# A change to a kernel

A Trainium2 kernel in Tile. Each change is traced through the code before it is run; then its result is given, and at the end why.

## The inputs

From the reference program:

~~~python
D_MODEL = 1024
BATCH = 1
SEQ = 256
DEPTH = 2
N_BRANCH = 4
BRANCH_W = D_MODEL // 4
POOL_WINDOWS = (2, 4, 8, 16)
POOL_GW = BRANCH_W // len(POOL_WINDOWS)
CONV_W = 3
DA_HEADS = 4
DA_HEAD_DIM = BRANCH_W // (2 * DA_HEADS)
DA_V_DIM = 2 * DA_HEAD_DIM
ROPE_THETA = 10000.0
Q_BLOCK = 128
SG_CHUNK = 128
SG_GROUPS = 4
SG_GW = BRANCH_W // SG_GROUPS
N_GROUPS = 4
EXPERTS_PER_GROUP = 4
N_EXPERTS = N_GROUPS * EXPERTS_PER_GROUP
TOP_K = 2
EXPERT_HIDDEN = 256
IN_COLS = BRANCH_W + 3 * BRANCH_W + 3 * BRANCH_W + 2 * BRANCH_W + N_BRANCH * D_MODEL
LN_EPS = 1e-5
NEG_INF = -1e30
DEEPNORM_ALPHA = (2 * DEPTH) ** 0.25
DEEPNORM_BETA = (8 * DEPTH) ** -0.25
kernel_name = 'hybrid_gated_pool_conv_diffattn_sgmlp_hmoe'
_drawn_inputs = setup_inputs
def setup_inputs(seed: int = 0) -> dict:
    key = jax.random.key(seed)
    ks = jax.random.split(key, 32)
    f32 = jnp.float32
    L = DEPTH
    def nrm(k, shape, scale):
        return jax.random.normal(k, shape, f32) * scale
    return {
        'x': nrm(ks[0], (BATCH, SEQ, D_MODEL), 1.0),
        'w_in': nrm(ks[1], (L, D_MODEL, IN_COLS), D_MODEL ** -0.5),
        'pool_w': nrm(ks[2], (L, len(POOL_WINDOWS), POOL_GW, POOL_GW), POOL_GW ** -0.5),
        'pool_scale': 1.0 + nrm(ks[3], (L, BRANCH_W), 0.02),
        'conv_w': nrm(ks[4], (L, CONV_W, BRANCH_W), CONV_W ** -0.5),
        'lam_q1': nrm(ks[5], (L, DA_HEAD_DIM), 0.1),
        'lam_k1': nrm(ks[6], (L, DA_HEAD_DIM), 0.1),
        'lam_q2': nrm(ks[7], (L, DA_HEAD_DIM), 0.1),
        'lam_k2': nrm(ks[8], (L, DA_HEAD_DIM), 0.1),
        'subln_g': 1.0 + nrm(ks[9], (L, DA_V_DIM), 0.02),
        'sg_ln_g': 1.0 + nrm(ks[10], (L, BRANCH_W), 0.02),
        'sg_ln_b': nrm(ks[11], (L, BRANCH_W), 0.02),
        'sg_w': nrm(ks[12], (L, SG_GROUPS, SG_CHUNK, SG_CHUNK), SG_CHUNK ** -0.5),
        'sg_b': 1.0 + nrm(ks[13], (L, SG_GROUPS, SG_CHUNK), 0.02),
        'w_branch': nrm(ks[14], (L, N_BRANCH, BRANCH_W, D_MODEL), BRANCH_W ** -0.5),
        'w_o': nrm(ks[15], (L, D_MODEL, D_MODEL), D_MODEL ** -0.5 * DEEPNORM_BETA),
        'ln1_g': 1.0 + nrm(ks[16], (L, D_MODEL), 0.02),
        'ln1_b': nrm(ks[17], (L, D_MODEL), 0.02),
        'w_rg': nrm(ks[18], (L, D_MODEL, N_GROUPS), D_MODEL ** -0.5),
        'b_rg': nrm(ks[19], (L, N_GROUPS), 0.01),
        'w_re': nrm(ks[20], (L, N_GROUPS, D_MODEL, EXPERTS_PER_GROUP), D_MODEL ** -0.5),
        'b_re': nrm(ks[21], (L, N_GROUPS, EXPERTS_PER_GROUP), 0.01),
        'w_gate': nrm(ks[22], (L, N_EXPERTS, D_MODEL, EXPERT_HIDDEN), D_MODEL ** -0.5),
        'w_up': nrm(ks[23], (L, N_EXPERTS, D_MODEL, EXPERT_HIDDEN), D_MODEL ** -0.5),
        'w_down': nrm(ks[24], (L, N_EXPERTS, EXPERT_HIDDEN, D_MODEL), EXPERT_HIDDEN ** -0.5 * DEEPNORM_BETA),
        'ln2_g': 1.0 + nrm(ks[25], (L, D_MODEL), 0.02),
        'ln2_b': nrm(ks[26], (L, D_MODEL), 0.02),
    }
def setup_inputs(seed=0):
    import zlib
    import numpy as np
    out = dict(_drawn_inputs(seed))
    spreads = {}
    factors = {'pool_scale': 8.0,
     'lam_q1': 3.562,
     'lam_k1': 3.184,
     'lam_q2': 3.397,
     'lam_k2': 6.155,
     'subln_g': 7.321,
     'sg_ln_g': 31.405,
     'sg_ln_b': 29.984,
     'sg_b': 21.436,
     'b_rg': 6.313,
     'b_re': 25.624}
    for name, (base, spread) in spreads.items():
        noise = np.random.default_rng([zlib.crc32(name.encode()), seed]).standard_normal(out[name].shape)
        drawn = base * np.exp(spread * noise) if base else spread * noise
        out[name] = __import__('jax').numpy.asarray(drawn.astype(out[name].dtype))
    for name, factor in factors.items():
        out[name] = (out[name] * factor).astype(out[name].dtype)
    return out
~~~

## The kernel

This version passes the check below. Parts that the changes do not touch are left out, as marked.

~~~python
import math
from contextlib import ExitStack, nullcontext
import numpy as np
import concourse.bass as bass
import concourse.tile as tile
from concourse import mybir
from concourse._compat import with_exitstack
F32 = mybir.dt.float32
F32R = mybir.dt.float32r
BF16 = mybir.dt.bfloat16
I32 = mybir.dt.int32
AF = mybir.ActivationFunctionType
OP = mybir.AluOpType
AX = mybir.AxisListType
L = 2
S = 256
D = 1024
P = 128
KD = D // P
ALPHA = (2 * L) ** 0.25
EPS = 1e-5
NU = 81
SCALE = 32 ** -0.5
# ... lines 24 to 37 stand in the diff
B_N = 916
def unit_names():
    n = [("p", c) for c in ("u", "vv", "v", "q", "k", "pool", "gb", "gc", "h")]
    for half in range(2):
        for bi, br in enumerate((0, 1, 3, 2)):
            n += [("t", br, half, 0), ("t", br, half, 1)]
            if bi % 2 == 0:
                n.append(("b", br, {0: 1, 3: 2}[br], half))
    n += [("o", kh, half) for kh in range(2) for half in range(2)]
    n += [("g", e, kh) if kh < 2 else ("d", e) for e in range(NE) for kh in range(3)]
    return n
@with_exitstack
def trunk(ctx: ExitStack, tc: tile.TileContext, x, xT, wu, rows, brow, lnp, cst, ut, out):
    nc = tc.nc
    V, A, G, T = nc.vector, nc.scalar, nc.gpsimd, nc.tensor
    dp = ctx.enter_context(tc.tile_pool(name="dp", bufs=1, space=bass.MemoryType.DRAM))
    x2d = dp.tile([P, 2, D], F32, name="x2d")
    cp = ctx.enter_context(tc.tile_pool(name="cp", bufs=1))
    raw_p = ctx.enter_context(tc.tile_pool(name="raw", bufs=RAW))
    sp_p = ctx.enter_context(tc.tile_pool(name="sp", bufs=SPL))
    mp = ctx.enter_context(tc.tile_pool(name="mp", bufs=1))
    big = ctx.enter_context(tc.tile_pool(name="big", bufs=1))
    sm = ctx.enter_context(tc.tile_pool(name="sm", bufs=2))
# ... lines 61 to 64 left out
    def nm(s):
        uid[0] += 1
        return f"{s}{uid[0]}"
    def f32(ap):
        return ap.bitcast(F32)
    def split(src, hi, lo, eng=V):
        A.copy(hi, src)
        eng.tensor_tensor(lo, src, f32(hi), op=OP.subtract)
    def psum():
        return ps_mm.tile([P, 512], F32, tag="mm", name=nm("mm"))
    def psumd():
        return ps_dn.tile([P, 512], F32, tag="dn", name=nm("dn"))
    def psum2():
        return [psumd(), psumd()]
    def psums():
        return ps_sm.tile([P, 512], F32, tag="sm", name=nm("ps"))
    class Unit:
        def __init__(self, l, i, pieces=1, raw=None):
            self.raw = raw if raw is not None else raw_p.tile([P, 2048], F32, tag="raw", name=nm("raw"))
            for q in range(pieces):
                c = slice(q * 2048 // pieces, (q + 1) * 2048 // pieces)
# ... lines 86 to 88 left out
        def quarter(self, q):
            if q % 2 == 0:
                hl = sp_p.tile([P, 2, 1024], F32R, tag="sp", name=nm("sp"))
                self.parts[q // 2] = (hl[:, 0], hl[:, 1])
            c = slice(q % 2 * 512, q % 2 * 512 + 512)
            split(self.raw[:, q * 512:(q + 1) * 512], *(h[:, c] for h in self.parts[q // 2]))
        def half(self, q, eng=None):
            if q not in self.parts:
                eng = eng or (G if q in self.pool else V)
                hl = sp_p.tile([P, 2, 1024], F32R, tag="sp", name=nm("sp"))
                hi, lo = hl[:, 0], hl[:, 1]
                split(self.raw[:, q * 1024:(q + 1) * 1024], hi, lo, eng)
# ... lines 101 to 106 left out
    def begin():
        xr = raw_p.tile([P, 2048], F32, tag="raw", name=nm("xr"))
        thi = big.tile([P, KD, S], F32R, tag="thi", name=nm("thi"))
        tlo = big.tile([P, KD, S], F32R, tag="tlo", name=nm("tlo"))
        u = Unit(0, 0, 0)
        for q in range(4):
            c = slice(q * 512, (q + 1) * 512)
            k = slice(q * 2, q * 2 + 2)
            nc.sync.dma_start(xr[:, c], xT[:, c])
            nc.sync.dma_start(u.raw[:, c], wu[0][:, c])
            split(xr[:, c].rearrange("p (k t) -> p k t", t=S), thi[:, k, :], tlo[:, k, :])
# ... lines 118 to 121 left out
    pw_ = psumd()
    for _ in range(WARM):
        T.matmul(pw_, warm[:, :P], warm, start=True, stop=True)
    u_, *first = begin()
    early = [u_, Unit(0, 1, 2), Unit(0, 2), Unit(0, 3)]
    cs = cp.tile([P, C_N], F32, name="cs")
    utb = cp.tile([P, 2, P], BF16, name="utb")
    with tc.issue_after(early[3].load.ins):
        nc.sync.dma_start(cs, cst)
        nc.sync.dma_start(utb, ut)
    oneb = cp.tile([P, P], BF16, name="oneb")
    G.memset(oneb, 1.0)
    onef = cp.tile([P, P], F32, name="onef")
    G.memset(onef, 1.0)
    cos = cs[:, C_COS:C_COS + 256]
    sin = cs[:, C_SIN:C_SIN + 256]
    rc = cs[:, C_RC:C_RC + 32].rearrange("p (j t) -> p j t", j=2)
# ... lines 139 to 144 stand in the diff
    maskb = utb[:, 1, :]
    idr = cp.tile([P, P], F32R, name="idr")
    G.tensor_copy(idr, ident)
    def rstd_of(var, n, tag):
        v = sm.tile([P, n], F32, tag=tag + "v", name=nm("v"))
        V.tensor_scalar(v, var, EPS, None, op0=OP.add)
        y = sm.tile([P, n], F32, tag=tag + "y", name=nm("y"))
        V.tensor_scalar(y.bitcast(I32), v.bitcast(I32), -0.5, 1597463007.0, op0=OP.mult, op1=OP.add)
        hv = sm.tile([P, n], F32, tag=tag + "hv", name=nm("hv"))
        V.tensor_scalar(hv, v, -0.5, None, op0=OP.mult)
        for _ in range(3):
            a = sm.tile([P, n], F32, tag=tag + "a", name=nm("a"))
# ... lines 157 to 161 left out
            y2 = sm.tile([P, n], F32, tag=tag + "y2", name=nm("y2"))
            V.scalar_tensor_tensor(y2, a, 1.5, y, op0=OP.add, op1=OP.mult)
            y = y2
        return y
    def three(ps, pairs, first=True, last=True):
        n = len(pairs) * 3
        i = 0
        for ah, al, bh, bl in pairs:
            for a, b in ((ah, bh), (al, bh), (ah, bl)):
                T.matmul(ps, a, b, start=(first and i == 0), stop=(last and i == n - 1))
                i += 1
    def stats(src, tag, w):
        st = sm.tile([P, len(src), 6], F32, tag=tag + "st", name=nm("st"))
        for i, s_ in enumerate(src):
            V.bn_stats(st[:, i, :], s_)
        mv = sm.tile([P, 2], F32, tag=tag + "mv", name=nm("mv"))
        V.bn_aggr(mv, st)
        return mv, rstd_of(mv[:, 1:2], 1, tag)
    def manual():
        return tc.manual_schedule(engines={mybir.EngineType.PE, mybir.EngineType.Activation, mybir.EngineType.DVE})
    HS = [slice(0, 512), slice(512, 1024)]
# ... lines 183 to 188 left out
    def tr4(src, t, half, ks=range(4)):
        tp = psums()
        for k in ks:
            T.transpose(tp[:, k * P:(k + 1) * P], src[:, t, (half * 4 + k) * P:(half * 4 + k + 1) * P], ident)
        return tp.rearrange("p (k c) -> p k c", k=4)[:, ks[0]:ks[-1] + 1, :]
    def row_to_channels(src, dst, t, half, ks=range(4)):
        A.copy(dst[:, half * 4 + ks[0]:half * 4 + ks[-1] + 1, t * P:(t + 1) * P], tr4(src, t, half, ks))
    def row_to_parts(src, hi, lo, t, half):
        d = (slice(None), slice(half * 4, half * 4 + 4), slice(t * P, (t + 1) * P))
        split(tr4(src, t, half), hi[d], lo[d])
    class Norm:
        def __init__(self, st, mv=None):
            t_ = lambda s_, w=1: sm.tile([P, w], F32, tag="ln" + s_, name=nm("n" + s_))
# ... lines 202 to 206 left out
            V.tensor_scalar(self.v, self.mv[:, 1:2], EPS, None, op0=OP.add)
            V.tensor_scalar(self.y.bitcast(I32), self.v.bitcast(I32), -0.5, 1597463007.0, op0=OP.mult, op1=OP.add)
# ... lines 209 to 211 left out
        def newton(self):
            V.scalar_tensor_tensor(self.a, self.y, self.hv[:, 0:1], self.y, op0=OP.mult, op1=OP.mult)
            V.scalar_tensor_tensor(self.y, self.a, 1.5, self.y, op0=OP.add, op1=OP.mult)
# ... lines 215 to 217 left out
        def offset(self):
            self.nmr = sm.tile([P, 1], F32, tag="lnnmr", name=nm("nmr"))
            V.tensor_tensor(self.nmr, self.nmu, self.y, op=OP.mult)
        def scale(self, xs, g, src):
            return V.scalar_tensor_tensor(xs, src, self.mv[:, 0:1], g, op0=OP.subtract, op1=OP.mult)
        def shift(self, xs, b):
            return V.scalar_tensor_tensor(xs, xs, self.y[:, 0:1], b, op0=OP.mult, op1=OP.add)
    class Router:
        def __init__(self, nrm, sw, lg, t):
            self.nrm, self.sw, self.lg, self.t = nrm, sw, lg, t
        def new(self, s_, shape, dt=F32):
            return sm.tile([P] + shape, dt, tag="r" + s_, name=nm("r" + s_))
        def first(self, s_, src, w):
# ... lines 231 to 234 left out
            V.tensor_tensor(c, src, m[:, :, None].to_broadcast([P, w, 4]), op=OP.is_equal)
# ... lines 236 to 315 left out
    def expert_act(ps, gate, si=None):
        si = si or act_tile()
# ... lines 318 to 320 left out
    def parts_of(ps, yy=None):
        yy = parts_tile() if yy is None else yy
        split(ps, yy[:, 0], yy[:, 1])
        return yy
    def tail(l, x_in, mhi, mlo, rw, wg, sw, unit, last):
        tks = [slice(0, P), slice(P, 2 * P)]
        x1 = big.tile([P, 2, D], F32, tag="xtok", name=nm("x1"))
        nc.sync.dma_start(x1, x_in)
        gb1 = load_norm(l, 0)
        rT = big.tile([P, KD, S], F32, tag="acc", name=nm("rT"))
# ... lines 331 to 341 left out
        at = {f_: i for i, f_ in enumerate(feed)}
# ... lines 343 to 355 left out
                        r = big.tile([P, 2048], F32, tag="acc", name=nm("w1"))
                    else:
                        r = None if (i if i < 8 else i - FIRST) % CYCLE in range(RAW) else sp_p.tile([P, 2048], F32, tag="sp", name=nm("wr"))
                    us.append(Unit(l, FIRST_E + 3 * feed[i][0] + feed[i][1], raw=r))
        two = []
# ... lines 361 to 364 left out
        def out_part(t, kh, half):
            three(po[t][half], [(mhi[:, 4 * kh + k, tks[t]], mlo[:, 4 * kh + k, tks[t]], *wo[kh, half][k]) for k in range(4)],
                  first=(kh == 0), last=(kh == 1))
# ... lines 368 to 373 left out
        def res(t, half, st, qs=(0, 1)):
            c = slice(half * 512 + qs[0] * 256, half * 512 + qs[-1] * 256 + 256)
            ps = po[t][half] if len(qs) == 2 else quarter[qs[0]]
# ... lines 377 to 379 left out
        def parts(t, half, n_):
            xs = x1[:, t, HS[half]]
# ... lines 382 to 396 left out
        def slots(t, e0, n):
            V.tensor_tensor(Q[t][:, e0:e0 + n, :], iota[:, None, :CAP].to_broadcast([P, n, CAP]),
                            rts[t].s16[:, e0:e0 + n, None].to_broadcast([P, n, CAP]), op=OP.is_equal)
        xg = [None, None]
        pgs = {}
        def gather(c, k, t):
            if xg[c] is None:
                xg[c] = mp.tile([P, KD, 512], F32, tag="T16b" if c == 0 else "T16a", name=nm("xg"))
            if t == 0:
                pgs[k] = psumd() if c or k in (4, 6) else psums() if k == 5 else psum()
# ... lines 407 to 409 left out
        def gathered(c, k):
            g_, b_ = rw[:, W_G1 + k:W_G1 + k + 1], rw[:, W_B1 + k:W_B1 + k + 1]
            if k % 2 == 0:
                A.activation(xg[c][:, k, :], pgs[k], AF.Identity, bias=b_, scale=g_)
            else:
                V.tensor_scalar(xg[c][:, k, :], pgs[k], g_, b_, op0=OP.mult, op1=OP.add)
        look(8)
        def keep_warm(q, n, ps):
            for _ in range(n):
                T.matmul(ps, idr, q[:, 0:8, :].rearrange("p e s -> p (e s)"), start=True, stop=True)
        with manual():
            st = [sm.tile([P, 4, 6], F32, tag=f"lnst{t}", name=nm("st")) for t in range(2)]
# ... lines 422 to 426 left out
            row_to_channels(x1, rT, 0, 0)
# ... lines 428 to 430 left out
            row_to_channels(x1, rT, 0, 1)
            lg0 = psumd()[:, :20]
# ... lines 433 to 436 left out
            logits(lg0, 0, range(KD))
# ... lines 438 to 445 left out
            row_to_channels(x1, rT, 1, 0)
# ... lines 447 to 449 left out
            lg1 = psumd()[:, :20]
            logits(lg1, 1, range(4))
            row_to_channels(x1, rT, 1, 1, range(0, 2))
            gather(0, 0, 0)
            res(1, 1, st[1], (1,))
            row_to_channels(x1, rT, 1, 1, range(2, 4))
# ... lines 456 to 472 left out
            for k in range(4):
                gather(0, k, 1)
                gathered(0, k)
            for k in range(4, 8):
                if k > 6:
                    gather(0, k, 0)
                gather(0, k, 1)
                gathered(0, k)
            slots(1, 8, 8)
# ... lines 482 to 489 stand in the diff
                for p_ in range(NP):
                    for t in range(2):
                        T.matmul(gp[:, p_, :], Q[t][:, 2 * p_:2 * p_ + 2, :].rearrange("p e s -> p (e s)"),
                                 rts[t].gh[:, 2 * p_:2 * p_ + 2, :].rearrange("p a b -> p (a b)"), start=(t == 0), stop=(t == 1))
                for j in range(2):
                    r = slice(j * CAP, (j + 1) * CAP)
                    V.tensor_reduce(gs[r, :], gp[r, :, 2 * j:2 * j + 2], axis=AX.X, op=OP.add)
            def counts():
                cn = psumd()[:, :16]
# ... lines 499 to 507 stand in the diff
                V.tensor_scalar(oh, key, top[:, i:i + 1], None, op0=OP.is_equal)
                for t in range(2):
                    sg = sm.tile([P, 2], F32, tag="osg", name=nm("osg"))
                    for j, v in enumerate((rts[t].s16, rts[t].g16)):
# ... lines 512 to 519 stand in the diff
                for j, w in enumerate((ww[:, 0:2048], ww[:, 2048:4096], wd)):
                    nc.sync.dma_start(w, wu[bass.ds(eu + j, 1)].rearrange("a p c -> p (a c)"))
            def gu(p, kh, ps):
                w = [raw(2 * p + j, kh) for j in range(2)]
                for k in range(4):
                    for j in range(2):
                        c = (p % 4) * P + j * CAP
                        T.matmul(ps[j * CAP:(j + 1) * CAP, :], xg[p // 4][:, 4 * kh + k, c:c + CAP],
                                 w[j][:, k * 512:(k + 1) * 512], start=(kh == 0 and k == 0), stop=(kh == 1 and k == 3))
            def down(p, aT, pd, halves=(0, 1)):
                w = [raw(2 * p + j, 2) for j in range(2)]
                for half in halves:
                    for k in range(2):
                        for j in range(2):
                            c = slice(j * CAP, (j + 1) * CAP)
                            T.matmul(pd[half][c, :], aT[:, k, c], w[j][:, k * 1024 + half * 512:k * 1024 + (half + 1) * 512],
                                     start=(k == 0), stop=(k == 1))
            def scatter(p, qt, yy, halves=(0, 1), ts=(0, 1)):
                for half in halves:
                    for t in ts:
                        for i in range(2):
                            T.matmul(acc[t][half], qt[:, tks[t]], yy[half][:, i], start=(p == 0 and i == 0), stop=(p == NP - 1 and i == 1))
            def residual_parts(t):
                hl = big.tile([P, 2, D], F32R, tag="acc", name=nm("hl"))
                A.mul(hl[:, 0], x1[:, t, :], ALPHA)
                V.scalar_tensor_tensor(hl[:, 1], x1[:, t, :], ALPHA, f32(hl[:, 0]), op0=OP.mult, op1=OP.subtract)
                return hl
            def residual_mm(t, hl):
                for half in range(2):
                    for i in range(2):
                        T.matmul(acc[t][half], idr, hl[:, i, HS[half]], start=False, stop=False)
            def start(p):
                ps = psums()
                gu(p, 0, ps)
                return ps
            def turn(p, si, todo=None, qt=None):
                tp = psums()
                for t in range(2):
                    T.transpose(tp[:, tks[t]], f32(Q[t][:, 2 * p:2 * p + 2, :].rearrange("p e s -> p (e s)")), ident)
                if todo:
                    scatter(*todo)
                for j in range(2):
                    T.transpose(tp[:, S + j * P:S + (j + 1) * P], si[:, j * P:(j + 1) * P], ident)
                aT = mp.tile([P, 2, P], F32, tag="aT", bufs=2, name=nm("aT"))
                A.copy(aT, tp[:, S:].rearrange("p (j q) -> p j q", j=2))
                qt = qt or slots_tile()
                A.copy(qt, tp[:, :S])
                return qt, aT
            def end(p, ps, si=None):
                gu(p, 1, ps)
                return expert_act(ps, gs[:, p:p + 1], si)
            def out_(p, qt, aT):
                pd = [psumd(), psumd()]
                down(p, aT, pd)
                return p, qt, [parts_of(pd[half]) for half in range(2)]
            ps = start(0)
            gu(0, 1, ps)
            slot_gates()
            si = expert_act(ps, gs[:, 0:1])
            counts()
            for t in range(2):
                for half in range(2):
                    xs = x1[:, t, HS[half]]
                    V.tensor_tensor(xs, xs, gb1[0][:, HS[half]], op=OP.mult)
                    V.tensor_tensor(xs, xs, gb1[1][:, HS[half]], op=OP.add)
            acc = None
            todo = None
            more = {1: (0, 1, 2, 3), 2: (4, 5, 6, 7)}
            def pair(p, si, todo, ps=None):
                ps = ps or start(p + 1)
                qt, aT = turn(p, si)
                if todo:
                    scatter(*todo)
                si = end(p + 1, ps)
                for k in more.get(p, ()):
                    for t in range(2):
                        gather(1, k, t)
                    gathered(1, k)
                return si, out_(p, qt, aT)
            si, todo = pair(0, si, None)
            acc = [[psum(), psum()] for _ in range(2)]
            for p in range(1, 4):
# ... lines 602 to 607 stand in the diff
            spare(0, CAP, fq, fg)
            ww = mp.tile([P, 4096], F32, tag="T16b", name=nm("ow"))
            wd = big.tile([P, 2048], F32, tag="thi", name=nm("od"))
        with tc.If(most > 16 * CAP + 15):
            fetch(0, ww, wd)
        with manual():
            hl = residual_parts(0)
            si, todo = pair(4, si, todo)
            residual_mm(0, hl)
            hl = residual_parts(1)
            si, todo = pair(5, si, todo)
            residual_mm(1, hl)
            gb2 = big.tile([P, 2, D], F32, tag="acc", name=nm("lnp"))
            nc.sync.dma_start(gb2, lnp[l, 2:4].partition_broadcast(P))
            ps = start(7)
            scatter(*todo)
        look(limit)
        qt, si7, yy = slots_tile(), act_tile(), [parts_tile() for _ in range(2)]
        def turn6():
            return turn(6, si, qt=qt)[1]
        def end6():
            end(7, ps, si7)
        def out6(aT, half):
# ... lines 631 to 649 stand in the diff
            if not last:
                nhi = big.tile([P, KD, S], F32R, tag="thi", name=nm("nhi"))
                nlo = big.tile([P, KD, S], F32R, tag="tlo", name=nm("nlo"))
            def split_next(n):
                for i in n if not last else ():
                    for q in range(2):
                        us[len(feed) + i].half(q, G)
            split_next((0, 1))
            if not last:
                keep_warm(Q[0], 18, psumd())
            st = [sm.tile([P, 2, 6], F32, tag=f"lnst{t}", name=nm("st")) for t in range(2)]
# ... lines 661 to 665 left out
            def scale(n_, t, half):
                n_.scale(y[:, t, HS[half]], gb2[:, 0, HS[half]], acc[t][half])
# ... lines 668 to 677 left out
            for half in range(2):
                V.bn_stats(st[0][:, half, :], acc[0][half])
            if last:
                sq = sm.tile([P, 6], F32, tag="sq", name=nm("sq"))
                mv = sq[:, 4:6]
                for half in range(2):
                    A.activation(y[:, 1, HS[half]], acc[1][half], AF.Identity, accum_out=sq[:, half:half + 1])
                n0 = Norm(st[0])
                nmu = sm.tile([P, 1], F32, tag="nmu2", name=nm("nmu"))
                V.tensor_scalar(nmu, sq[:, 0:1], sq[:, 1:2], -1.0 / D, op0=OP.add, op1=OP.mult)
                n0.newton()
                for half in range(2):
                    A.activation(y[:, 1, HS[half]], acc[1][half], AF.Square, bias=nmu, accum_out=sq[:, 2 + half:3 + half])
                scale(n0, 0, 0)
                for half in range(2):
                    ys = y[:, 1, HS[half]]
                    A.activation(ys, acc[1][half], AF.Identity, bias=nmu)
# ... lines 695 to 699 left out
                A.mul(ys, ys, n0.y)
                V.tensor_scalar(mv[:, 1:2], sq[:, 2:3], sq[:, 3:4], 1.0 / D, op0=OP.add, op1=OP.mult)
# ... lines 702 to 705 left out
                G.tensor_tensor(ys, ys, gb2[:, 1, HS[0]], op=OP.add)
# ... lines 707 to 712 left out
                done(1, 1)
            else:
                norm2(0)
                for half in range(2):
                    V.bn_stats(st[1][:, half, :], acc[1][half])
                    done(0, half)
                split_next((2, 3))
                norm2(1)
                for half in range(2):
# ... lines 722 to 798 stand in the diff
        def unit():
            i = nxt_u[0]
            nxt_u[0] += 1
            if i < len(early):
                return early[i]
            return Unit(l, i)
        lam_init = 0.8 - 0.6 * math.exp(-0.3 * l)
        tks = [slice(0, P), slice(P, 2 * P)]
        merged = big.tile([P, 2, D], F32, tag="acc", name=nm("acc"))
        mhi = mlo = None
        if True:
# ... lines 810 to 819 left out
            ps = {}
            for i, q, t in [(i, q, t) for i in range(2) for q in range(4) for t in range(2)] if l == 0 else \
                    [(i, q, t) for t in range(2) for i in range(2) for q in range(4)]:
                if q == 0:
                    ps[i, t] = psum()[:, :256]
                w = us[i].views(q // 2, 4)[q % 2 * 2:q % 2 * 2 + 2]
                three(ps[i, t], [(thi[:, 2 * q + k, tks[t]], tlo[:, 2 * q + k, tks[t]], *w[k]) for k in range(2)],
                      first=(q == 0), last=(q == 3))
                if q == 3:
                    A.activation(uv[:, t, i * 256:(i + 1) * 256], ps[i, t], AF.Gelu_apprx_tanh)
            u = unit()
            pv = [psum()[:, :256] for _ in range(2)]
            for q in range(2):
                for t in range(2):
                    three(pv[t], [(thi[:, 4 * q + k, tks[t]], tlo[:, 4 * q + k, tks[t]], *w) for k, w in enumerate(u.views(q, 4))],
                          first=(q == 0), last=(q == 1))
            for t in range(2):
                A.copy(vt[:, t, :], pv[t])
            wr = rw[:, W_R:W_R + 160].rearrange("p (k c) -> p k c", k=KD)
            wg = big.tile([P, KD, 40], F32, tag="wg", name=nm("wg"))
            V.tensor_tensor(wg[:, :, 0:20], wr, rw[:, W_G1:W_G1 + 8, None].to_broadcast([P, KD, 20]), op=OP.mult)
            V.tensor_tensor(wg[:, :, 20:40], wr, rw[:, W_B1:W_B1 + 8, None].to_broadcast([P, KD, 20]), op=OP.mult)
            wsum = sm.tile([P, 40], F32, tag="wsum", name=nm("wsum"))
            V.tensor_reduce(wsum, wg.rearrange("p k c -> p c k"), axis=AX.X, op=OP.add)
            pw = psums()[:, :40]
            T.matmul(pw, onef, wsum, start=True, stop=True)
            sw = sm.tile([P, 40], F32, tag="sw", name=nm("sw"))
            V.tensor_copy(sw[:, 0:20], pw[:, 0:20])
            V.tensor_tensor(sw[:, 20:40], pw[:, 20:40], bc[:, B_R:B_R + 20], op=OP.add)
            def proj_ch():
                u = unit()
                res = [psum()[:, :S] for _ in range(2)]
                for q in range(2):
                    for j in range(2):
                        c = slice(j * P, (j + 1) * P)
                        three(res[j], [(w[0][:, c], w[1][:, c], thi[:, 4 * q + k, :], tlo[:, 4 * q + k, :])
                                       for k, w in enumerate(u.views(q, 4))], first=(q == 0), last=(q == 1))
                return res
            yhl = mp.tile([P, 2, 4, 2, S], F32R, tag="T16b", name=nm("yhl"))
# ... lines 859 to 868 left out
            for name in ("q", "k"):
                res = proj_ch()
                src = mp.tile([P, 2, S], F32, tag="qk", bufs=2, name=nm("qk"))
                for j in range(2):
# ... lines 873 to 876 left out
                    V.tensor_tensor(src[:, j, :], src[:, j, :], tmp, op=OP.add)
                rot.append(src)
            qr, kr = rot
            A.mul(gsub, bc[:, B_SUB:B_SUB + 256], 1.0 - lam_init)
            def get_lam(after):
                pr = sm.tile([P, 2, 32], F32, tag="lam", name=nm("pr"))
# ... lines 883 to 885 left out
                ls = sm.tile([P, 2], F32, tag="ls", name=nm("ls"))
                V.tensor_reduce(ls, pr, axis=AX.X, op=OP.add)
                le = sm.tile([P, 2], F32, tag="le", name=nm("le"))
                with tc.issue_after(after.ins):
                    A.activation(le, ls, AF.Exp)
# ... lines 891 to 895 left out
            for t in range(2):
                nk = (t + 1) * P
                po = psums()[:, :256]
                for hp in range(2):
# ... lines 900 to 927 left out
                    tp = psums().rearrange("p (h k) -> p h k", h=2)[:, :, :nk]
# ... lines 929 to 931 left out
                    aT = mp.tile([P, 2, 256], F32, tag="aT", bufs=2, name=nm("aT"))[:, :, :nk]
# ... lines 933 to 947 left out
                tp = psums()
# ... lines 949 to 983 left out
            for j in range(2):
                A.copy(gbt[:, j, :], res[j])
            res = proj_ch()
            for j in range(2):
                A.copy(gct[:, j, :], res[j])
# ... lines 989 to 991 left out
            for j in range(2):
                V.tensor_tensor(z[:, j, 2:2 + S], res[j], gct[:, j, :], op=OP.mult)
            for j in range(2):
                w = [rw[:, W_CW + 3 * j + i:W_CW + 3 * j + i + 1] for i in range(3)]
                A.mul(gct[:, j, :], z[:, j, 0:S], w[0])
                for i in (1, 2):
                    V.scalar_tensor_tensor(gct[:, j, :], z[:, j, i:i + S], w[i], gct[:, j, :], op0=OP.mult, op1=OP.add)
            V.tensor_tensor(gct, gct, gbt, op=OP.mult)
            split(gct, yh[1], yl[1])
            wsm = rw[:, W_WS:W_WS + 512].rearrange("p (g t) -> p g t", g=4)
            G.affine_select(wsm, wsm, pattern=[[0, 4], [1, P]], base=0, channel_multiplier=-1,
                            compare_op=OP.is_ge, fill=0.0)
            for t in range(2):
# ... lines 1005 to 1007 left out
                V.scalar_tensor_tensor(vn, vv, mv[:, 0:1], bc[:, B_SG:B_SG + 256], op0=OP.subtract, op1=OP.mult)
                V.scalar_tensor_tensor(vn, vn, rs[:, 0:1], bc[:, B_SBB:B_SBB + 256], op0=OP.mult, op1=OP.add)
                pg = psums()[:, :256]
                yd = mp.tile([P, 256], F32, tag="yc", bufs=2, name=nm("yd"))
                for g in range(4):
                    c = slice(g * 64, (g + 1) * 64)
                    T.matmul(pg[:, c], wsm[:, g, :], vn[:, c], start=True, stop=True)
                for g in range(4):
                    c = slice(g * 64, (g + 1) * 64)
                    V.scalar_tensor_tensor(yd[:, c], pg[:, c], rw[:, W_SB + g:W_SB + g + 1], uv[:, t, c],
                                           op0=OP.add, op1=OP.mult)
                tp = psums()
                for j in range(2):
                    T.transpose(tp[:, j * P:(j + 1) * P], yd[:, j * P:(j + 1) * P], ident)
                split(tp[:, :256].rearrange("p (j q) -> p j q", j=2), yh[3][:, :, tks[t]], yl[3][:, :, tks[t]])
            for half in range(2):
                wb = None
                for bi, br in enumerate((0, 1, 3, 2)):
                    g_ = mp.tile([P, 2, 512], F32, tag="gate", bufs=2, name=nm("gate"))
                    pg = [psum(), psum()]
                    for kh in range(2):
                        u = unit()
                        for q in range(2):
                            k0 = kh * 4 + q * 2
                            for t in range(2):
                                three(pg[t], [(thi[:, k0 + k, tks[t]], tlo[:, k0 + k, tks[t]], *w) for k, w in enumerate(u.views(q, 2))],
                                      first=(k0 == 0), last=(k0 == 6))
                    for t in range(2):
                        A.activation(g_[:, t, :], pg[t], AF.Sigmoid)
# ... lines 1037 to 1039 left out
                    for t in range(2):
                        three(pb[t], [(yh[br][:, k, tks[t]], yl[br][:, k, tks[t]], *w) for k, w in enumerate(wb.views(bi % 2, 2))])
                    md = merged[:, :, HS[half]]
                    for t in range(2):
                        V.tensor_tensor(md[:, t, :] if bi == 0 else g_[:, t, :], pb[t], g_[:, t, :], op=OP.mult)
                    if bi > 0:
                        V.tensor_tensor(md, md, g_, op=OP.add)
                if half == 0:
                    mhl = mp.tile([P, 2, KD, S], F32R, tag="T16a", name=nm("mhl"))
                    mhi, mlo = mhl[:, 0], mhl[:, 1]
                for t in range(2):
                    tp = psums()
                    for k in range(4):
                        T.transpose(tp[:, k * P:(k + 1) * P], merged[:, t, (half * 4 + k) * P:(half * 4 + k + 1) * P], ident)
                    d = (slice(None), slice(half * 4, half * 4 + 4), tks[t])
                    split(tp.rearrange("p (k c) -> p k c", k=4), mhi[d], mlo[d])
            return tail(l, x_in, mhi, mlo, rw, wg, sw, unit, last)
    xt, (thi, tlo) = x, first
    for l in range(L):
        r = layer(l, xt, thi, tlo, l == L - 1, early)
        if r is not None:
            xt, thi, tlo, early = r
def constants():
    c = np.zeros((P, C_N), np.float32)
    half = 16
    inv = (np.float32(10000.0) ** (-np.arange(half, dtype=np.float32) / np.float32(half))).astype(np.float32)
    ang = (np.arange(S, dtype=np.float32)[:, None] * inv[None, :]).astype(np.float32)
    co = np.cos(ang.astype(np.float64)).astype(np.float32).T
    si = np.sin(ang.astype(np.float64)).astype(np.float32).T
    c[:, C_COS:C_COS + 256] = np.tile(co, (8, 1))
    c[:, C_SIN:C_SIN + 256] = np.tile(np.concatenate([-si, si], 0), (4, 1))
    i = np.arange(P)
    t = np.arange(S)
    for j in range(2):
        for q in range(2):
            w = (2, 4, 8, 16)[2 * j + q]
# ... lines 1076 to 1084 stand in the diff
    u = np.zeros((P, 2, P), np.float32)
    u[:, 0] = i[:, None] < i[None, :]
    u[:, 1] = np.where(i[:, None] >= i[None, :], 0.0, -1e30)
    import ml_dtypes
    u = u.astype(ml_dtypes.bfloat16)
    return c, u
COLS = {"pool": 0, "gb": 256, "gc": 512, "h": 768, "q": 1024, "k": 1280, "v": 1536, "u": 1792, "vv": 2048}
def kernel(**inputs):
    import concourse.bacc as bacc
    from concourse.bass_utils import run_bass_kernel_spmd
    I = {k: np.asarray(v) for k, v in inputs.items()}
    f = np.float32
# ... lines 1097 to 1099 left out
    units = np.empty((L * NU, P, 2048), f)
    for l in range(L):
        for i, n in enumerate(unit_names()):
# ... lines 1103 to 1107 left out
            elif n[0] == "b":
                units[l * NU + i] = np.concatenate(
# ... lines 1110 to 1114 left out
            elif n[0] == "g":
                r = slice(n[2] * 512, (n[2] + 1) * 512)
                w = np.concatenate([I["w_gate"][l, n[1]][r], I["w_up"][l, n[1]][r]], axis=1)
# ... lines 1118 to 1120 left out
    rows = np.zeros((L, P, W_N), f)
    brow = np.zeros((L, B_N), f)
    lnp = np.zeros((L, 4, D), f)
    for l in range(L):
# ... lines 1125 to 1130 left out
        wr = np.concatenate([I["w_rg"][l], I["w_re"][l].transpose(1, 0, 2).reshape(D, 16)], axis=1)
        rows[l, :, W_R:W_R + 160] = wr.reshape(KD, P, 20).transpose(1, 0, 2).reshape(P, 160)
        rows[l, :, W_G1:W_G1 + 8] = I["ln1_g"][l].reshape(KD, P).T
        rows[l, :, W_B1:W_B1 + 8] = I["ln1_b"][l].reshape(KD, P).T
        rows[l, :, W_WS:W_WS + 512] = I["sg_w"][l].transpose(2, 0, 1).reshape(P, 512)
        brow[l, B_SUB:B_SUB + 256] = np.tile(I["subln_g"][l], 4)
# ... lines 1137 to 1146 left out
    arrs = {
        "x": x.reshape(2, P, D).transpose(1, 0, 2),
        "xT": x.T.reshape(KD, P, S).transpose(1, 0, 2).reshape(P, 2048),
# ... lines 1150 to 1153 left out
    for name, a in arrs.items():
        a = np.ascontiguousarray(a)
        arrays[f"in_{name}_dram"] = a
        args.append(nc.dram_tensor(f"in_{name}_dram", a.shape, mybir.dt.from_np(a.dtype), kind="ExternalInput").ap())
    args.append(nc.dram_tensor("out_0_dram", (S, D), F32, kind="ExternalOutput").ap())
# ... lines 1159 to 1161 left out
    return r.results[0]["out_0_dram"].reshape(1, S, D)
~~~

## The check

Each version is built for the chip and then run in the instruction-level simulator with its race detector on. The run must end, and the outputs must be finite and agree with the reference within bounds. A version can fail by a data race, a semaphore race, a deadlock, NaN or inf, wrong values, a read of memory that it has not written, or a refusal by the build. The simulator fills memory that was never written with NaN and refuses most reads of bytes that still belong to an earlier tile. Tile gives a tile its slot at its first write; tiles of one tag take their slots in the order in which the code first writes them, while other ready work may be reordered; a deadlock over slots is found when the kernel is built.

## Change 1, to the kernel above

~~~diff
--- before.py
+++ after.py
@@ -24,14 +24,15 @@
 RAW = 4
 SPL = 8
 CAP = 64
+MORE = 32
 NE = 16
 NP = NE // 2
 CYCLE = RAW + SPL
 FIRST = CYCLE + 3
 WARM = 10
 FIRST_E = 33
-C_COS, C_SIN, C_RC, C_IOTA, C_PERM, C_ID, C_REV, C_15 = 0, 256, 512, 544, 800, 928, 1056, 1060
-C_N = 1076
+C_COS, C_SIN, C_RC, C_IOTA, C_ODD, C_ID, C_REV, C_15 = 0, 256, 512, 544, 800, 802, 930, 934
+C_N = 950
 W_PS, W_CW, W_SB, W_R, W_WS, W_PW, W_G1, W_B1 = 0, 2, 8, 12, 172, 684, 940, 948
 W_N = 956
 B_SUB, B_SG, B_SBB, B_R, B_LAM = 0, 256, 512, 768, 788
@@ -139,6 +140,7 @@
     iota = cs[:, C_IOTA:C_IOTA + 256]
     ident = cs[:, C_ID:C_ID + 128]
     rev = cs[:, C_REV:C_REV + 4]
+    odd = cs[:, C_ODD:C_ODD + 2]
     down15 = cs[:, C_15:C_15 + 16]
     identb = cp.tile([P, P], BF16, name="identb")
     G.tensor_copy(identb, ident)
@@ -482,8 +484,8 @@
             finish(r0.gate(), r1.gate())
             gs = sm.tile([P, NP], F32, tag="gs", name=nm("gs"))
             key = sm.tile([P, 16], F32, tag="key", name=nm("key"))
-            top = sm.tile([P, 8], F32, tag="top", name=nm("top"))
-            topi = sm.tile([P, 8], I32, tag="topi", name=nm("topi"))
+            top = sm.tile([P, 9], F32, tag="top", name=nm("top"))
+            topi = sm.tile([P, 9], I32, tag="topi", name=nm("topi"))
             ei = sm.tile([P, 8], I32, tag="ei", name=nm("ei"))
             def slot_gates():
                 gp = psumd()[:, :NE * 2].rearrange("p (a b) -> p a b", b=4)
@@ -499,9 +501,10 @@
                 for t in range(2):
                     T.matmul(cn, oneb, rts[t].sel, start=(t == 0), stop=(t == 1))
                 V.scalar_tensor_tensor(key, cn, 16.0, down15, op0=OP.mult, op1=OP.add)
-                V.max(top, key)
+                V.max(top[:, 0:8], key)
+                V.scalar_tensor_tensor(top[:, 8:9], top[:, 0:1], -16.0 * MORE, top[:, 1:2], op0=OP.add, op1=OP.max)
                 V.tensor_copy(topi, top)
-                V.tensor_scalar(ei, topi, 15, None, op0=OP.bitwise_and)
+                V.tensor_scalar(ei, topi[:, 0:8], 15, None, op0=OP.bitwise_and)
                 V.tensor_scalar(ei, ei, -3, 45 + l * NU + FIRST_E, op0=OP.mult, op1=OP.add)
             def spare(i, base, q, gt):
                 oh = sm.tile([P, 16], F32, tag="oh", name=nm("oh"))
@@ -512,8 +515,8 @@
                         m = sm.tile([P, 16], F32, tag="om", name=nm("om"))
                         V.tensor_tensor(m, v, oh, op=OP.mult)
                         V.tensor_reduce(sg[:, 0:1] if j == 0 else gt[:, t:t + 1], m, axis=AX.X, op=OP.add)
-                    V.tensor_scalar(q[t].rearrange("p (j s) -> p j s", j=2),
-                                    iota[:, None, base:base + CAP].to_broadcast([P, 2, CAP]), sg[:, 0:1], None, op0=OP.is_equal)
+                    V.tensor_scalar(q[t].rearrange("p (j s) -> p j s", j=4),
+                                    iota[:, None, base:base + MORE].to_broadcast([P, 4, MORE]), sg[:, 0:1], None, op0=OP.is_equal)
             def fetch(i, ww, wd):
                 eu = nc.values_load(ei[0:1, i:i + 1], engines=(mybir.EngineType.SP,), min_val=l * NU + FIRST_E,
                                     max_val=l * NU + FIRST_E + 45)
@@ -602,6 +605,7 @@
                 si, todo = pair(p, si, todo)
                 if p == 1:
                     most = nc.values_load(topi[0:1, 0:1], min_val=0, max_val=16 * S + 15)
+                    rest = nc.values_load(topi[0:1, 8:9], min_val=-16 * MORE, max_val=16 * S + 15)
             oo = big.tile([P, 1040], F32, tag="tlo", name=nm("oo"))
             fq = [oo[:, 768 + t * P:768 + (t + 1) * P] for t in range(2)]
             fg = oo[:, 1024:1026]
@@ -631,19 +635,22 @@
             pd = {half: psumd()}
             down(6, aT, pd, (half,))
             parts_of(pd[half], yy[half])
-        overflow(topi, most, spare, fetch, ww, wd, oo, fq, fg, x1, acc, (turn6, end6, out6))
-        todo, si = (6, qt, yy), si7
+        todo = 6, qt, yy
+        overflow(topi, (most, rest), spare, fetch, ww, wd, oo, fq, fg, x1, acc,
+                 (turn6, end6, out6, lambda: scatter(*todo, (0, 1), (0,))))
+        si = si7
         with manual():
             if last:
                 A.activation(gs[:, 0:1], gs[:, 0:1], AF.Square)
-            qt, aT = turn(7, si, (*todo, (0, 1), (0,)))
+            qt, aT = turn(7, si)
+            scatter(*todo, (0,), (1,))
             pd = [psumd(), psumd()]
             down(7, aT, pd)
             yl_ = big.tile([P, 2, 2, 512], F32R, tag="xtok", name=nm("yl"))
             yy = []
             for half in range(2):
                 yy.append(parts_of(pd[half], yl_[:, half]))
-            scatter(*todo, (0, 1), (1,))
+            scatter(*todo, (1,), (1,))
             for t in range(2):
                 scatter(7, qt, yy, (0, 1), (t,))
             y = mp.tile([P, 2, D], F32, tag="T16a", name=nm("y"))
@@ -722,77 +729,97 @@
                     done(1, half)
                 nc.sync.dma_start(x2d, y)
         return None if last else (x2d, nhi, nlo, us[len(feed):])
-    def overflow(topi, k0, spare, fetch, ww, wd, oo, q, gt, x1, acc, pair):
+    def overflow(topi, counts, spare, fetch, ww, wd, oo, q, gt, x1, acc, pair):
         tks = [slice(0, P), slice(P, 2 * P)]
-        xs = oo[:, 0:512].rearrange("p (k s) -> p k s", k=KD)
-        si = oo[:, 512:640]
-        aT = oo[:, 640:768]
-        yo = sp_p.tile([P, 2, 512], F32R, tag="sp", name=nm("yo"))
+        rows4 = [slice(j * MORE, (j + 1) * MORE) for j in range(4)]
+        xs = oo[:, 0:256].rearrange("p (k s) -> p k s", k=KD)
+        xt = oo[:, 256:512]
+        su = oo[:, 512:576]
+        si = oo[:, 576:704]
+        aT = oo[:, 704:768].rearrange("p (k s) -> p k s", k=2)
+        yo = sp_p.tile([P, 2, 2, 256], F32R, tag="sp", name=nm("yo"))
         qt = slots_tile()
         def chunk(i, base, pair=None):
             if i or base > CAP:
                 fetch(i, ww, wd)
                 spare(i, base, q, gt)
-            pg = psumd()
-            for k in range(KD):
-                for t in range(2):
-                    T.matmul(pg[:, k * CAP:(k + 1) * CAP], x1[:, t, k * P:(k + 1) * P], q[t][:, :CAP], start=(t == 0), stop=(t == 1))
-            A.copy(xs, pg.rearrange("p (k s) -> p k s", k=KD))
+            pg = psumd()[:, :256]
+            for t in range(2):
+                for j in range(4):
+                    T.matmul(pg[rows4[j], :], q[t][:, :MORE], x1[:, t, j * 256:(j + 1) * 256], start=(t == 0), stop=(t == 1))
+            A.copy(xt, pg)
             if pair:
                 at = pair[0]()
+            tp = psumd()[:, :S]
+            for t in range(2):
+                T.transpose(tp[:, tks[t]], q[t], ident)
+            V.tensor_copy(qt, tp)
+            tp = psumd()[:, :S]
+            for h in range(2):
+                T.transpose(tp[:, tks[h]], xt[:, tks[h]], ident)
+            A.copy(xs.rearrange("p (j h) s -> p h j s", h=2), tp.rearrange("p (h j s) -> p h j s", h=2, j=4))
+            if pair:
+                pair[2](at, 0)
             gp = psumd()[:, :1]
             for t in range(2):
                 T.matmul(gp, q[t], gt[:, t:t + 1], start=(t == 0), stop=(t == 1))
             g_ = sm.tile([P, 1], F32, tag="og", name=nm("og"))
             V.tensor_copy(g_, gp)
-            tp = psumd()[:, :S]
-            for t in range(2):
-                T.transpose(tp[:, tks[t]], q[t], ident)
-            V.tensor_copy(qt, tp)
-            ps = psumd()
-            wv = ww.rearrange("p (k g j c) -> p k j g c", k=KD, g=2, j=2)
+            ps = psumd()[:, :P].rearrange("p (g c) -> p g c", g=2)
+            wv = ww.rearrange("p (k g j c) -> p k j g c", k=KD, g=2, j=4)
             for k in range(KD):
-                for j in range(2):
-                    T.matmul(ps[j * CAP:(j + 1) * CAP, 0:256].rearrange("p (g c) -> p g c", g=2), xs[:, k, :], wv[:, k, j],
-                             start=(k == 0), stop=(k == KD - 1))
-            A.activation(si, ps[:, 0:P], AF.Silu)
-            V.scalar_tensor_tensor(si, ps[:, P:2 * P], g_[:, 0:1], si, op0=OP.mult, op1=OP.mult)
+                for j in range(4):
+                    T.matmul(ps[rows4[j]], xs[:, k, :], wv[:, k, j], start=(k == 0), stop=(k == KD - 1))
+            A.activation(su, ps[:, 0, :], AF.Silu)
+            V.scalar_tensor_tensor(si.rearrange("p (b c) -> p b c", b=2), ps[:, 1:2, :].to_broadcast([P, 2, 64]), g_[:, 0:1],
+                                   su[:, None, :].to_broadcast([P, 2, 64]), op0=OP.mult, op1=OP.mult)
             if pair:
-                pair[2](at, 0)
+                pair[2](at, 1)
             tp = psumd()[:, :P]
             T.transpose(tp, si, ident)
-            A.copy(aT, tp)
-            if pair:
-                pair[2](at, 1)
-            pd = psumd()
-            for k in range(2):
-                for j in range(2):
-                    T.matmul(pd[j * CAP:(j + 1) * CAP, :], aT[:, k * CAP:(k + 1) * CAP], wd[:, k * 1024 + j * 512:k * 1024 + (j + 1) * 512],
-                             start=(k == 0), stop=(k == 1))
-            yy = parts_of(pd, yo)
+            for b in range(2):
+                r = slice(b * 64, b * 64 + 64)
+                A.copy(aT[r], tp[r].rearrange("p (k b s) -> p b k s", k=2, b=2)[:, b])
             if pair:
                 pair[1]()
+            pd = psumd()[:, :256]
+            for k in range(2):
+                for j in range(4):
+                    T.matmul(pd[rows4[j], :], aT[:, k, :], wd[:, k * 1024 + j * 256:k * 1024 + (j + 1) * 256],
+                             start=(k == 0), stop=(k == 1))
+            for b in range(2):
+                A.mul(yo[:, 0, b], pd, odd[:, b:b + 1])
+                V.scalar_tensor_tensor(yo[:, 1, b], pd, odd[:, b:b + 1], f32(yo[:, 0, b]), op0=OP.mult, op1=OP.subtract)
+            if pair:
+                pair[3]()
             for t in range(2):
                 for half in range(2):
-                    r = slice(half * CAP, (half + 1) * CAP)
+                    r = slice(half * 64, half * 64 + 64)
                     for i_ in range(2):
-                        T.matmul(acc[t][half], qt[r, tks[t]], yy[r, i_], start=False, stop=False)
+                        T.matmul(acc[t][half], qt[r, tks[t]], yo[r, i_].rearrange("p b c -> p (b c)"), start=False, stop=False)
         def past(base, i):
-            k_ = nc.values_load(topi[0:1, i:i + 1], min_val=0, max_val=16 * S + 15) if i or base > CAP else k0
-            first = i == 0 and base == CAP
-            with tc.If(k_ > 16 * base + 15) as c:
-                with manual():
-                    chunk(i, base, pair if first else None)
-                if i == 0 and base + CAP < S:
-                    past(base + CAP, 0)
-                if i + 1 < 2 * S // (base + 1):
-                    past(base, i + 1)
-            if first:
+            if base == CAP and i == 0:
+                with tc.If(counts[0] > 16 * CAP + 15) as c:
+                    with manual():
+                        chunk(0, CAP, pair)
+                    with tc.If(counts[1] > 16 * CAP + 15):
+                        past(CAP + MORE, 0)
+                        past(CAP, 1)
                 with c.Else(), manual():
                     at = pair[0]()
                     pair[1]()
                     for half in range(2):
                         pair[2](at, half)
+                    pair[3]()
+                return
+            k_ = nc.values_load(topi[0:1, i:i + 1], min_val=0, max_val=16 * S + 15)
+            with tc.If(k_ > 16 * base + 15):
+                with manual():
+                    chunk(i, base)
+                if i == 0 and base + MORE < S:
+                    past(base + MORE, 0)
+                if i + 1 < 2 * S // (base + 1):
+                    past(base, i + 1)
         past(CAP, 0)
     def layer(l, x_in, thi, tlo, last, early):
         nxt_u = [0]
@@ -1076,9 +1103,8 @@
             c[q * 64:(q + 1) * 64, C_RC + 16 * j:C_RC + 16 * (j + 1)] = (
                 np.float32(1.0) / np.minimum(t[:16] + 1, w).astype(np.float32))
     c[:, C_IOTA:C_IOTA + 256] = np.arange(1, 257)
-    for p in range(P):
-        b, r = divmod(p, 32)
-        c[b * 32 + (r + 16) % 32, C_PERM + p] = 1.0
+    for b in range(2):
+        c[:, C_ODD + b] = np.arange(P) // MORE % 2 == b
     c[:, C_ID:C_ID + 128] = np.eye(P)
     c[:, C_REV:C_REV + 4] = [4, 3, 2, 1]
     c[:, C_15:C_15 + 16] = 15 - np.arange(16)
~~~

### Trace

1. Hunks in order.
 - Constants: `MORE = 32`. `C_PERM` (128 columns) goes and `C_ODD` (2 columns) comes, so `C_ID`, `C_REV`, `C_15` and `C_N` move.
 - `odd` view of `cs`.
 - `top` and `topi` grow to 9 columns, and column 8 is a new value.
 - `spare` makes 4 copies of 32 slots.
 - `rest` is loaded from `topi[0:1, 8:9]`.
 - `todo` is bound before `overflow`, and a fourth callback scatters pair 6 for t=0. The tail's scatter is split.
 - `overflow` is rewritten: new layout of `oo`, `yo` shape, PSUM views `pg`, `tp`, `ps`, `pd`, and new recursion in `past`.
 - `constants()` fills the `C_ODD` columns.

2. Constant columns. iota is 544..799, `C_ODD` 800..801, `C_ID` 802..929, `C_REV` 930..933, `C_15` 934..949, and `C_N` is 950. There is no overlap. Does anything still name `C_PERM`? The printed block of `cs` views has no perm view, and the one printed use in `constants()` is removed. Lines 873 to 876 are unseen, so nothing is claimed about them.

3. `top[:, 8:9]` = max(top0 - 512, top1). A key is 16*count + 15 - e. `rest > 1039` therefore means count0 - 32 > 64 or count1 > 64: the largest expert exceeds 96, or a second one exceeds 64. Those are exactly the cases that need more than chunk(0, 64). Column 8 is written before `V.tensor_copy(topi, top)`, so `topi[0:1, 8:9]` holds data. The maximum includes top1, which is positive, so the negative `min_val` is only a loose bound and the register never holds a negative number. `ei` has 8 columns and reads `topi[:, 0:8]`, so the shapes agree.

4. `spare`: `q[t]` has 128 columns, viewed as 4 x 32. The iota slice at base 64 holds 65..96. At base 224 it ends at column 256, the last of the iota. Both operands are [P,4,32].

5. Coverage in `past`. Base 64: chunk 0 under `counts[0]`, then i=1..6, since 512//65 = 7 and the test is i+1 < 7. At most 7 experts can exceed 64. Base 96: 512//97 = 5, i=0..4. Base 128: 3; 160: 3; 192: 2; 224: 2, and 224+32 < 256 is false, so it stops. An expert i=1 with 130 tokens gets 65..96 from past(64,1), 97..128 from past(96,1) and 129.. from past(128,1). Each of those is nested under i=0 of its base, whose count is at least as large. No range is skipped or taken twice.

6. Layout of `oo`: `xs` 0..255, `xt` 256..511, `su` 512..575, `si` 576..703, `aT` 704..767, `fq` 768..1023, `fg` 1024..1025. They are disjoint and inside 1040.

7. Gather. `pg[rows4[j], :]` has M=32, K=128, N=256, starting at partitions 0, 32, 64, 96. t is the outer loop, so four groups are open in one bank at once. Does one start wipe another? Per the Trainium skill's PSUM page, `first_mm` clears the bank only over the quadrants written, and each group owns one quadrant. Safe. All 128 partitions are written before `A.copy(xt, pg)`.

8. Transposes. Row 32j+s, column h*128+c is channel j*256+h*128+c, so k = 2j+h. `xs` viewed as "(j h) s -> h j s" gives [P,2,4,32], and `tp` as "(h j s)" matches. For j=3, h=1, k=7: correct.

9. Gate and up. `wv` has c = 4096/(8*2*4) = 64. Per k the 512 columns are gate 256 then up 256, so j picks hidden j*64..j*64+63. `ps[rows4[j]]` is [32,2,64] and so is `wv[:, k, j]`'s free shape. The product reads one PSUM tensor (`ps`) and one SBUF tensor (`su`) plus the SBUF scalar `g_`, within VectorE's limit of one PSUM tensor input. `gp` comes from the full `q[t]`, so the gate is repeated over all four copies.

10. `si` repeats 64 columns twice. After the transpose, partition b*64+c, column j*32+s holds hidden j*64+c. `aT` needs hidden k*128+b*64+c, thus j = 2k+b. The view "p (k b s) -> p b k s" at b selects that. Both partition halves are written, at starts 0 and 64.

11. Down. `pd` row 32j+s holds output channels j*256... `wd` at k*1024+j*256 is the right slice. The mask: `odd[:, b]` is 1 where (p//32)%2 == b. Scatter half=1 contracts partitions 64..127, j=2 and 3; j=2 is kept only in b=0 (columns 0..255 of the half), j=3 only in b=1. Output channel 512+b*256+c is right. Masked entries are finite times 0. hi and lo are both F32R, and `qt` rows match by (j s). Half 0 and half 1 are different row tiles, but they write `acc[t][0]` and `acc[t][1]`, separate tiles and so separate banks.

12. Is `yo` overwritten early by a second chunk? It is one tile, so Tile's tracking makes the `A.mul` wait for the scatter matmuls. Its bytes are 4096 per partition, as before.

13. Callback `lambda: scatter(*todo, (0, 1), (0,))` binds late. `todo` is (6, qt, yy) and is not reassigned before the call; `si = si7` follows `overflow`, so `turn6` sees the old `si`. `out6` writes the same list objects in `yy` before `pair[3]` in both branches. Pair 6 is then added: t=0 both halves in the callback, t=1 half 0 after `turn(7, si)`, t=1 half 1 later. Each is added once, and stop comes only with p=7.

14. Deadlock over slots. `psumd` tiles in the chunk: `pg`, `tp`, `tp`, out6's, `gp`, `ps`, out6's, `tp`, `pd`. The pool's depth is unprinted, but `out_` already holds two. Each tile is consumed before the second next is first written: out6(at,1) comes while `ps` has been read and `gp` is done. `turn(7)`'s slot tile is first written while `todo`'s is still needed for t=1, which was also so with the old trailing scatter, so the slot demand there does not grow. Moving `pair[1]` before `pd` keeps it after both `out6` halves.

15. Control flow. `c.Else()` directly follows its If, with the inner If closed inside. Loaded values reach about eight along the deepest chain (most, rest, i=1..6), against seven before. The limit is not printed; this is a small residual risk, as is the build's view of a negative `min_val`.

16. Weighing. Index maps, masks, coverage and scatter counts all close. The riskiest new access is the masked scatter `yo[r, i_]`, closed by `c[:, C_ODD + b] = np.arange(P) // MORE % 2 == b`. What remains is builder behaviour. The forecast is that the version passes.

Verdict before the run: it passes the check (chance of passing: 84 in 100).

### Result

The version passed the check.

## Why change 1 passed

A near version failed with a data race:

~~~text
PsumBankConflict: PSUM bank conflict (core 0): PE WRITE(mm1261_8320) and the earlier PE WRITE(mm1261_8320) both use PSUM bank 2, partitions 0-31, and nothing orders them: the earlier instruction is PE instruction #3217 and engine PE is only synchronized with PE instructions through #3211. PSUM collision: two Tensor Engine matmuls from different row tiles (stationary operands at SBUF partitions 0 and 32, tiling mode 32x128) write the same PSUM bank quadrant (partitions 0-127 and 0-127) without ordering. The PE array runs different row tiles of one tiling mode concurrently; on trn2 this is NRT error 1004 (PSUM_COLLISION) at 4 or more fp32 columns per matmul and silently wrong sums at 1-2 colum [cut]
~~~

From that version to this one (the hunks that bear on the fault; 4 others are left out):

~~~diff
--- before.py
+++ after.py
@@ -736,5 +738,5 @@
         si = oo[:, 576:704]
         aT = oo[:, 704:768].rearrange("p (k s) -> p k s", k=2)
-        yo = sp_p.tile([P, 2, 256], F32R, tag="sp", name=nm("yo"))
+        yo = sp_p.tile([P, 2, 2, 256], F32R, tag="sp", name=nm("yo"))
         qt = slots_tile()
         def chunk(i, base, pair=None):
@@ -786,12 +788,14 @@
                     T.matmul(pd[rows4[j], :], aT[:, k, :], wd[:, k * 1024 + j * 256:k * 1024 + (j + 1) * 256],
                              start=(k == 0), stop=(k == 1))
-            split(pd, yo[:, 0], yo[:, 1])
+            for b in range(2):
+                A.mul(yo[:, 0, b], pd, odd[:, b:b + 1])
+                V.scalar_tensor_tensor(yo[:, 1, b], pd, odd[:, b:b + 1], f32(yo[:, 0, b]), op0=OP.mult, op1=OP.subtract)
             if pair:
                 pair[3]()
             for t in range(2):
-                for j in range(4):
+                for half in range(2):
+                    r = slice(half * 64, half * 64 + 64)
                     for i_ in range(2):
-                        T.matmul(acc[t][j // 2][:, j % 2 * 256:j % 2 * 256 + 256], qt[rows4[j], tks[t]], yo[rows4[j], i_],
-                                 start=False, stop=False)
+                        T.matmul(acc[t][half], qt[r, tks[t]], yo[r, i_].rearrange("p b c -> p (b c)"), start=False, stop=False)
         def past(base, i):
             if base == CAP and i == 0:
~~~

The place most exposed is the overflow scatter. In the near version the contraction was split by `rows4[j]`: `qt[rows4[j], tks[t]]` against `yo[rows4[j], i_]`, so the stationary operands started at partitions 0, 32, 64 and 96, and j=0 and j=1 both wrote `acc[t][0]`. The message names that: stationary operands at partitions 0 and 32, tiling mode 32x128, one PSUM bank, nothing ordering them. The rule is in the message and in the PSUM page of the Trainium skill: matmuls from different row tiles may not write one bank × quadrant at the same time, even into different columns.

The passing version contracts `r = slice(half * 64, half * 64 + 64)`, so each bank `acc[t][half]` receives only one row tile of that loop, 0 or 64. The 64 rows hold two quarters of the channels, so `yo` gets two column blocks, and `odd[:, b:b + 1]` zeroes the quarter that does not belong in block b. `c[:, C_ODD + b] = np.arange(P) // MORE % 2 == b` supplies the mask. The sum is unchanged, since masked entries add zero.

Gather, gate/up and down use all 128 partitions as stationary rows. Their `rows4[j]` is on the output, hence column tiles, which may share a bank.

On a chip. No chip run of this version is shown, and a pass in the simulator leaves that open.

The trace in hindsight. The forecast was right. Step 11 decided it: "Half 0 and half 1 are different row tiles, but they write `acc[t][0]` and `acc[t][1]`". It names the hazard and the separate banks, and its mask arithmetic recounts correctly. It did not say that the mask exists to allow this 64-row contraction.

Step 5 also recounts correctly at "i=1..6, since 512//65 = 7 and the test is i+1 < 7. At most 7 experts can exceed 64": `2 * S // (base + 1)` is 512//65 = 7, and the ranges are right. 

Step 14 rested on an unprinted pool depth and step 2 on left-out lines. The pass settles, for the build and simulator, the slots, the perm columns, the negative `min_val` and the register count in step 15.

To carry over. When a change splits a matmul's contraction into partition slices, list for each PSUM bank the start partitions of the stationary operands that write it; two different row tiles of one tiling mode in one bank × quadrant collide unless ordered, whereas slices on the output side are column tiles and may share the bank.
